# A change to a kernel

A Trainium2 kernel in raw Bass. Each change is traced through the code before it is run; then its result is given, and at the end why.

## The inputs

From the reference program:

~~~python
D_MODEL = 1024
BATCH = 1
SEQ = 256
DEPTH = 1
DEC_BATCH = 8
DEC_SEQ = 4
PAST_LEN = 256
PAGE_SIZE = 128
HEAD_DIM = 64
MIX_WIDTH = D_MODEL
SB_WIDTH = MIX_WIDTH // 2
NSA_WIDTH = MIX_WIDTH - SB_WIDTH
H_SB = SB_WIDTH // HEAD_DIM
H_NSA = NSA_WIDTH // HEAD_DIM
KV_GROUPS = 2
HPG = H_NSA // KV_GROUPS
COMP_BLOCK = 32
COMP_STRIDE = 16
COMP_HID = 128
SEL_BLOCK = 64
TOP_N = 8
WINDOW = 512
Q_BLOCK = 128
PEER_HEADS = 8
N_KEYS = 128
N_EXPERTS = N_KEYS * N_KEYS
PEER_TOPK = 16
D_KEY = 256
TOK_CHUNK = 256
ALPHA = (2.0 * DEPTH) ** 0.25
BETA = (8.0 * DEPTH) ** -0.25
LN_EPS = 1e-5
NEG = -1e30
FORCE = 1e4
SCALE = HEAD_DIM ** -0.5
OFF_SBKV = SB_WIDTH
OFF_QB = 3 * SB_WIDTH
OFF_NSAKV = OFF_QB + NSA_WIDTH
OFF_WIN = OFF_NSAKV + 4 * KV_GROUPS * HEAD_DIM
OFF_GATE = OFF_WIN + 2 * KV_GROUPS * HEAD_DIM
IN_COLS = OFF_GATE + 3 * H_NSA
kernel_name = 'hybrid_stickbreak_nsa_peer_step'
_drawn_inputs = setup_inputs
def setup_inputs(seed: int = 0) -> dict:
    key = jax.random.key(seed)
    ks = jax.random.split(key, 20)
    nrm = lambda k, shape, scale: jax.random.normal(k, shape, jnp.float32) * scale
    n_pages = PAST_LEN // PAGE_SIZE
    n_used = DEC_BATCH * n_pages
    n_pool = n_used + max(1, n_used // 4)
    win_buf = min(WINDOW, PAST_LEN)
    page_table = jax.random.permutation(ks[0], n_pool)[:n_used].reshape(DEC_BATCH, n_pages).astype(jnp.int32)
    return {
        'x_prompt': nrm(ks[1], (BATCH, SEQ, D_MODEL), 1.0),
        'x_sample': nrm(ks[2], (DEC_BATCH, DEC_SEQ, D_MODEL), 1.0),
        'cache_sb_kv': nrm(ks[3], (DEPTH, n_pool, PAGE_SIZE, 2, H_SB, HEAD_DIM), 1.0),
        'cache_nsa_kv': nrm(ks[4], (DEPTH, n_pool, PAGE_SIZE, 4, KV_GROUPS, HEAD_DIM), 1.0),
        'cache_win_kv': nrm(ks[5], (DEPTH, DEC_BATCH, win_buf, 2, KV_GROUPS, HEAD_DIM), 1.0),
        'page_table': page_table,
        'w_in': nrm(ks[6], (DEPTH, D_MODEL, IN_COLS), D_MODEL ** -0.5),
        'cmp_pe': nrm(ks[7], (DEPTH, 2, COMP_BLOCK, HEAD_DIM), 0.1),
        'cmp_w1': nrm(ks[8], (DEPTH, 2, COMP_BLOCK, HEAD_DIM, COMP_HID), (COMP_BLOCK * HEAD_DIM) ** -0.5),
        'cmp_w2': nrm(ks[9], (DEPTH, 2, COMP_HID, HEAD_DIM), COMP_HID ** -0.5),
        'mix_norm_g': 1.0 + nrm(ks[10], (DEPTH, MIX_WIDTH), 0.02),
        'w_out': nrm(ks[11], (DEPTH, MIX_WIDTH, D_MODEL), BETA * MIX_WIDTH ** -0.5),
        'ln1_g': 1.0 + nrm(ks[12], (DEPTH, D_MODEL), 0.02),
        'ln1_b': nrm(ks[13], (DEPTH, D_MODEL), 0.02),
        'peer_w_q': nrm(ks[14], (DEPTH, D_MODEL, PEER_HEADS * D_KEY), D_MODEL ** -0.5),
        'peer_sub_keys': nrm(ks[15], (DEPTH, PEER_HEADS, 2, N_KEYS, D_KEY // 2), (D_KEY // 2) ** -0.5),
        'peer_u': nrm(ks[16], (DEPTH, N_EXPERTS, D_MODEL), D_MODEL ** -0.5),
        'peer_v': nrm(ks[17], (DEPTH, N_EXPERTS, D_MODEL), BETA),
        'ln2_g': 1.0 + nrm(ks[18], (DEPTH, D_MODEL), 0.02),
        'ln2_b': nrm(ks[19], (DEPTH, D_MODEL), 0.02),
    }
def setup_inputs(seed=0):
    import zlib
    import numpy as np
    out = dict(_drawn_inputs(seed))
    spreads = {}
    factors = {}
    for name, (base, spread) in spreads.items():
        noise = np.random.default_rng([zlib.crc32(name.encode()), seed]).standard_normal(out[name].shape)
        drawn = base * np.exp(spread * noise) if base else spread * noise
        out[name] = __import__('jax').numpy.asarray(drawn.astype(out[name].dtype))
    for name, factor in factors.items():
        out[name] = (out[name] * factor).astype(out[name].dtype)
    return out
~~~

## The kernel

This version passes the check below. Parts that the changes do not touch are left out, as marked.

~~~python
from contextlib import ExitStack
import numpy as np
import concourse.bass as bass
from concourse import mybir
F32 = mybir.dt.float32
F32R = mybir.dt.float32r
I32 = mybir.dt.int32
U32 = mybir.dt.uint32
ALU = mybir.AluOpType
ACT = mybir.ActivationFunctionType
AX = mybir.AxisListType.X
D = 1024
KD = D // 128
TP = 256
NB = 8
TS = 4
T = TP + NB * TS
TOK = [(0, 128), (128, 128), (256, 32)]
PAST = 256
PAGES = NB * 2
HD = 64
# ... lines 22 to 25 left out
NC_ = 15
NSEQ = 1 + NB
ZT = 23
KA, VA, QB, CK, SK, SV, WK, WV, GT = 4, 8, 12, 16, 18, 19, 20, 21, 22
NE = 128
# ... lines 31 to 35 left out
def constants():
# ... lines 37 to 50 left out
    bias = np.zeros((128, 8, 2, NC_))
# ... lines 52 to 77 left out
    cb, ct = (col % 64) // 8, col % 4
# ... lines 79 to 86 left out
    order, at, parts = {}, 0, []
# ... lines 88 to 95 left out
NLIVE = sum(CONST[n][1] for n in ("ident", "ones", "iota", "rowoff", "rowlen"))
def trunk(nc, xT, w_in, w_gate, w_out, w_q, keysT, uT, v, w1, pe_cmp, w2, vecs, cache_sb, cache_nsa,
# ... lines 98 to 100 left out
    with ctx:
# ... lines 102 to 104 left out
        def at(name, shape, where, dt=F32):
            return nc.alloc_sbuf_tensor_at(name, [shape[0]] + list(shape[1:]), dt, offset=base + 4 * where)
        def bump(words):
            placed[0] += (words + 15) // 16 * 16
            return placed[0] - (words + 15) // 16 * 16
# ... lines 110 to 113 left out
            return n
        at_con = bump(NCONST)
# ... lines 116 to 122 stand in the diff
        at_w1 = bump(4096)
        rest = bump(256)
# ... lines 125 to 133 left out
        at_e = o + PAGES * 512
        sqb = kvs[:, 0:KD, 512:512 + T]
        o += PAGES * 1024
# ... lines 137 to 159 stand in the diff
        o += 256
        wg = at("wg", [128, KD, 24], o)
# ... lines 162 to 164 left out
        grow = at("grow", [128, 2, 3], o)
        gtmp = at("gtmp", [128, 2, 24], o + 16)
# ... lines 167 to 180 stand in the diff
        ptns = at("ptns", [32, 2, 256], at_w1 + 3072)
        ptcs = at("ptcs", [NC_, 256], at_w1 + 3584)
        ssc = at("ssc", [128, 2, NC_], at_w1 + 3840)
# ... lines 184 to 188 left out
        h_hi = at("h_hi", [128, KD, T], at_h, F32R)
        h_lo = at("h_lo", [128, KD, T], at_con + NLIVE, F32R)
# ... lines 191 to 215 left out
        gates = at("gates", [128, NE, T], at_a)
        u_out = at("u_out", [128, 2, T], at_x)
        slotT = at("slotT", [128, 3, T], at_x + 2 * T)
# ... lines 219 to 227 stand in the diff
        ps = ctx.enter_context(nc.psum_tensor("ps", [128, 8, 512], F32))
        def k(name, rows=128):
            a, n = CONST[name]
            return con[0:rows, a:a + n]
        def sem(name):
            return ctx.enter_context(nc.semaphore(name))
        con_in, small_in, pt_in, cmp_in, nsk_in, win_in, keys_in = map(
            sem, ("con_in", "small_in", "pt_in", "cmp_in", "nsk_in", "win_in", "keys_in"))
        x_in = [sem(f"x_in{q}") for q in range(4)]
        kv_in = [sem(f"kv_in{q}") for q in range(4)]
        x_h, x_l, o_h, o_l = map(sem, ("x_h", "x_l", "o_h", "o_l"))
# ... lines 239 to 245 stand in the diff
            "ss_half", "ss_qk", "ss_ln", "ss_sp", "ss_tri", "ss_arg", "ss_w", "ss_pv", "ss_o"))
        nc_qk, nc_s, nc_e, nc_p, nc_t, nc_pt = map(sem, ("nc_qk", "nc_s", "nc_e", "nc_p", "nc_t", "nc_pt"))
        np_qk, np_s, np_e, np_p, np_t, np_pt, np_pv, np_o = map(sem, (
            "np_qk", "np_s", "np_e", "np_p", "np_t", "np_pt", "np_pv", "np_o"))
        ns_qk, ns_r, ns_t, ns_s, ns_e, ns_p, ns_tb, ns_pt, ns_pv, ns_o = map(sem, (
            "ns_qk", "ns_r", "ns_t", "ns_s", "ns_e", "ns_p", "ns_tb", "ns_pt", "ns_pv", "ns_o"))
        rm_sq, rm_mm, rm_sd, rm_on = map(sem, ("rm_sq", "rm_mm", "rm_sd", "rm_on"))
        m_pre = sem("m_pre")
        ln_mm, ln_c, ln_sq, ln_v, ln_sd, ln_g, ln_h = map(sem, (
            "ln_mm", "ln_c", "ln_sq", "ln_v", "ln_sd", "ln_g", "ln_h"))
        h_h, h_l, q_sb, s_mm, s_sb = map(sem, ("h_h", "h_l", "q_sb", "s_mm", "s_sb"))
        part_hi, part_lo, w_mm = map(sem, ("part_hi", "part_lo", "w_mm"))
        rt_exp_in, rt_exp, rt_pick, rt_t, rt_slot = map(sem, ("rt_exp_in", "rt_exp", "rt_pick", "rt_t", "rt_slot"))
# ... lines 259 to 265 stand in the diff
        AT_OUT, AT_Q = N_IN, N_IN + N_OUT
        AT_U = AT_Q + N_Q
        AT_V = AT_U + NE
        def filled(n):
            return n % 4, 16 * (n // 4 + 1)
        U_ALONE = NE - T // 8
        def place(n):
            return n % 4 if n < AT_U + U_ALONE else 4 + n % 2
        block = ctx.enter_context(nc.Block())
        @block.sync
        def _(sp):
            def load(n, src):
                if n >= 4:
                    sp.wait_ge(part_lo, 2 * (n - 3))
                sp.dma_start(ring[:, n % 4, :], src).then_inc(full[n % 4], 16)
# ... lines 281 to 291 stand in the diff
                load(AT_Q + n, w_q[n])
            tile = lambda t, i, r: t[bass.ds(4 * i + r, 1)].rearrange("a p c -> (a p) c")
            def store(r, act_done, dst):
                sp.wait_ge(u_act, act_done)
                sp.dma_start(dst, u_out[:, r % 2, :]).then_inc(spill[r % 2], 16)
# ... lines 297 to 300 left out
            with sp.Fori(2, NE // 4) as i:
                for r in range(4):
                    sp.wait_ge(part_lo, 8 * i + 2 * (AT_U + r - 3))
                    sp.dma_start(ring[:, (AT_U + r) % 4, :], tile(uT, i, r)).then_inc(full[(AT_U + r) % 4], 16)
                    store(r, 4 * i + r - 1, tile(a_dram, i - 2 + r // 2, (r + 2) % 4))
# ... lines 306 to 317 stand in the diff
                    sp.dma_start(ring[:, (AT_V + r) % 4, :], tile(v, i, r)).then_inc(full[(AT_V + r) % 4], 16)
                    sp.wait_ge(y_l, 4 * i + r - 3)
                    sp.dma_start(a_in[:, r, :], tile(a_dram, i, r)).then_inc(a_full[r], 16)
            for c in range(0, KD, 2):
                sp.wait_ge(ln_h, c + 2)
                sp.dma_start(y_out[:, c:c + 2, :], sqb[:, c:c + 2, :]).then_inc(out_y, 16)
            sp.wait_ge(out_y, 16 * KD // 2)
            sp.wait_ge(out_kv, 32)
            sp.wait_ge(out_win, 48)
# ... lines 327 to 334 stand in the diff
            nc.gpsimd.memset(qbd_a[:, :, :, :], 0.0)
            nc.gpsimd.memset(qbd_b[:, :, :], 0.0).then_inc(zero_done, 1)
# ... lines 337 to 339 left out
            for n in range(PAGES):
                b, p = n // 2, n % 2
                pool.dma_start(cmpT[:, 2 + 2 * b:4 + 2 * b, :, 64 * p:64 * p + 64].rearrange("p g k n -> p (g k) n"),
                               src(cache_cmp, n).rearrange("a p g k n -> (a p) (g k) n")).then_inc(cmp_in, 16)
            pool.wait_ge(w_mm, 2 * N_IN)
# ... lines 345 to 350 left out
            pool.dma_start(kv_out[:, 0:8, :], zT[:, KA:KA + 8, :]).then_inc(out_kv, 16)
            pool.dma_start(kv_out[:, 8:14, :], zT[:, CK:CK + 6, :]).then_inc(out_kv, 16)
            pool.wait_ge(v_sb, 3)
# ... lines 354 to 357 left out
            pool.wait_ge(h_l, KD)
            pool.dma_start(keys[:, :, :], keysT).then_inc(keys_in, 16)
        @block.tensor
        def _(pe):
            mm = nc.tensor.matmul
            ident = k("ident")
            pe.sem_inc(g_mm, 2)
            def parts(slot, hi_, lo_, c, bank, start, stop):
                block_ = slice(c * 128, (c + 1) * 128)
                hi, lo = w_hi[slot][:, block_], w_lo[slot][:, block_]
# ... lines 368 to 375 stand in the diff
                    if kd % 4 == 3:
                        ins.then_inc(w_mm, 1)
                    between(kd)
# ... lines 379 to 393 stand in the diff
            ins.then_inc(gate_mm, 1)
            pe.wait_ge(con_in, 16)
            pe.wait_ge(z_sb, 4 + ZT)
            for tt, (t0, n) in enumerate(TOK):
                a, b = (4, 6, 0)[tt], (5, 7, 1)[tt]
                tok = slice(t0, t0 + n)
                for j in range(4):
                    nc.tensor.transpose(ps[0:n, a, j * 128:(j + 1) * 128], zT[:, VA + j, tok], ident)
                nc.tensor.transpose(ps[0:n, b, 0:128], zT[:, SV, tok], ident)
                nc.tensor.transpose(ps[0:n, b, 128:256], zT[:, WV, tok], ident)
# ... lines 404 to 438 stand in the diff
                hp, half = h // 2, slice((h % 2) * HD, (h % 2 + 1) * HD)
                b = 1 + h % 2
                mm(ps[:, b, 0:256], zT[half, KA + hp, 0:128], zT[half, hp, 0:256], start=True, stop=True)
                mm(ps[:, b, 256:384], zT[half, KA + hp, 128:256], zT[half, hp, 128:256],
                   start=True, stop=True).then_inc(sb_qk, 1)
            def sb_sums(h):
                pe.wait_ge(sb_sp, h + 1)
                if h >= 2:
                    pe.wait_ge(sb_arg, h - 1)
                b, x = 3 + h % 2, (h % 2) * 384
                mm(ps[:, b, 0:256], k("negtri"), sp_[:, x:x + 256], start=True, stop=False)
                mm(ps[:, b, 128:256], k("negones"), sp_[:, x + 256:x + 384], start=False, stop=False)
                mm(ps[:, b, 0:128], ident, k("block"), start=False, stop=True)
                mm(ps[:, b, 256:384], k("negtri"), sp_[:, x + 256:x + 384], start=True, stop=False)
                mm(ps[:, b, 256:384], ident, k("block"), start=False, stop=True).then_inc(sb_tri, 1)
            def sb_values(h):
# ... lines 455 to 460 left out
                mm(ps[half, b, 0:256], vnat[:, 0, hp, half], wb[:, x:x + 256], start=True, stop=False)
                mm(ps[half, b, 128:256], vnat[:, 1, hp, half], wb[:, x + 256:x + 384],
# ... lines 463 to 472 stand in the diff
                        c = p * 256 + hp * 64 + h * 8
                        ins = mm(ps[:, 0, c:c + 8], kvs[:, 2 * h + p, hp * 128:(hp + 1) * 128], qbd_a[:, hp, h, :],
# ... lines 475 to 503 left out
            pe.wait_ge(nsk_in, 16 * PAGES)
# ... lines 505 to 580 left out
            pe.wait_ge(ss_w, 1)
# ... lines 582 to 622 left out
            for w in range(2):
# ... lines 624 to 634 stand in the diff
                    ins = mm(ps[:, 0, 0:T], k("ones"), x[:, c, :], start=c == 0, stop=c == KD - 1)
                ins.then_inc(ln_mm, 1)
                for c in range(KD):
                    pe.wait_ge(ln_sq, KD * n + c + 1)
# ... lines 639 to 649 stand in the diff
                if tt:
# ... lines 651 to 673 left out
            with pe.Fori(0, T // 32) as i:
                for r in range(4):
                    def pair(kd):
# ... lines 677 to 686 left out
                        ins.then_inc(g_mm, 1)
# ... lines 688 to 690 left out
            pe.wait_ge(u_act, 4 + NE)
            def experts_down(r, lows, ready, start, stop):
                pe.wait_ge(y_l, ready)
                for c in range(KD):
                    if c % 4 == 0:
                        pe.wait_ge(part_lo, lows[c // 4])
                    ins = parts(4 + r % 2, y_hi[:, r % 2, :], y_lo[:, r % 2, :], c, c, start, stop)
                    if c % 4 == 3:
                        ins.then_inc(w_mm, 1)
# ... lines 700 to 708 left out
        def _(act):
            A = nc.scalar.activation
            done = [0]
            def link(ins):
                done[0] += 1
                ins.then_inc(act_link, 1)
                act.wait_ge(act_link, done[0])
            def high(ring_slot, arrived, slot, half=None, used=None):
                act.wait_ge(full[ring_slot], arrived)
                if used is not None:
                    act.wait_ge(w_mm, used)
                x = slice(0, D) if half is None else slice(half * D // 2, (half + 1) * D // 2)
                nc.scalar.copy(w_hi[slot][:, x], ring[:, ring_slot, x]).then_inc(part_hi, 2 if half is None else 1)
            def high_of(n, used=None):
                high(*filled(n), place(n), used=used)
            high_of(0)
            for c in range(KD):
                act.wait_ge(x_in[c // 2], 16)
                nc.scalar.copy(x_hi[:, c, :], xTs[:, c, :]).then_inc(x_h, 1)
# ... lines 728 to 730 left out
            with act.Fori(0, 4) as i:
                for r in range(4):
                    act.wait_ge(w_mm, 8 * i + 2 * (r + 1))
                    nc.scalar.copy(zT[:, bass.ds(4 * i + r, 1), :], ps[:, r:r + 1, 0:T]).then_inc(z_sb, 1)
                    high(r, 16 * i + 32, r)
            for c in range(16, N_IN):
                act.wait_ge(w_mm, 2 * (c + 1))
                nc.scalar.copy(zT[:, c, :], ps[:, c % 4, 0:T]).then_inc(z_sb, 1)
# ... lines 739 to 741 left out
            nc.scalar.copy(zT[0:24, GT, :], ps[0:24, 2, 0:T]).then_inc(z_sb, 1)
            for tt, (t0, n) in enumerate(TOK):
                a, b = (4, 6, 0)[tt], (5, 7, 1)[tt]
                act.wait_ge(v_mm, tt + 1)
                nc.scalar.copy(vnat[0:n, tt, 0:4, :], ps[0:n, a, :].rearrange("p (a b) -> p a b", b=128))
                nc.scalar.copy(vnat[0:n, tt, 4:6, :], ps[0:n, b, 0:256].rearrange("p (a b) -> p a b", b=128))
# ... lines 748 to 767 stand in the diff
                if h >= 2:
                    act.wait_ge(sb_arg, h - 1)
                nc.scalar.copy(zb[:, x], ps[:, 1 + h % 2, 0:384])
                ins = A(lb[:, x], ps[:, 1 + h % 2, 0:384], ACT.Abs)
                ins.then_inc(sb_zc, 1)
                act.wait_ge(sb_zc, h + 1)
                link(A(lb[:, x], lb[:, x], ACT.Exp, scale=-1.0))
                A(lb[:, x], lb[:, x], ACT.Ln, bias=1.0).then_inc(sb_ln, 1)
            def sb_exp(h):
                x = slice((h % 2) * 384, (h % 2) * 384 + 384)
                act.wait_ge(sb_arg, h + 1)
# ... lines 779 to 786 stand in the diff
            act.wait_ge(ss_qk, 1)
            act.wait_ge(sb_arg, 8)
            parts = ((slice(0, 128), slice(0, 512), 0), (slice(0, 32), slice(512, 768), 7))
# ... lines 790 to 799 left out
            A(sc_[:, :, :], sc_[:, :, :], ACT.Exp).then_inc(nc_e, 1)
# ... lines 801 to 804 left out
            ins.then_inc(ss_w, 1)
# ... lines 806 to 819 left out
            for n in range(8):
# ... lines 821 to 834 left out
                nc.scalar.copy(ptb[:, n % 2, :, :], ps[:, 4:6, 0:384]).then_inc(np_pt, 1)
            act.wait_ge(ns_tb, 1)
            nc.scalar.copy(ptss[:, :, :], ps[:, 2:4, :])
            nc.scalar.copy(ptns[:, :, :], ps[0:32, 0, :].rearrange("p (a b) -> p a b", b=256))
            nc.scalar.copy(ptcs[:, :], ps[0:NC_, 1, 0:256]).then_inc(ns_pt, 1)
# ... lines 840 to 846 stand in the diff
            act.wait_ge(rm_sd, 1)
            A(srow[:, :], srow[:, :], ACT.Sqrt).then_inc(rm_sd, 1)
            act.wait_ge(ns_o, 1)
            act.wait_ge(np_o, 4)
            for c in range(4, KD):
                A(sqb[:, c, :], oT[:, c, :], ACT.Square).then_inc(rm_sq, 1)
            for c in range(4):
                act.wait_ge(rm_on, c + 1)
                nc.scalar.copy(o_hi[:, c, :], oT[:, c, :]).then_inc(o_h, 1)
            act.wait_ge(rm_sd, 3)
            A(rrow[:, :], rrow[:, :], ACT.Sqrt).then_inc(rm_sd, 1)
# ... lines 858 to 867 stand in the diff
                    A(sqb[:, c, :], x[:, c, :], ACT.Square).then_inc(ln_sq, 1)
                act.wait_ge(ln_sd, 2 * n + 1)
                A(srow[:, :], srow[:, :], ACT.Sqrt).then_inc(ln_sd, 1)
                for c in range(KD):
                    act.wait_ge(ln_g, KD * n + c + 1)
                    A(out[:, c, :], x[:, c, :], ACT.Identity, bias=vec[:, b, c:c + 1]).then_inc(done, 1)
# ... lines 874 to 877 left out
            for m in range(N_Q):
                act.wait_ge(w_mm, 2 * (AT_Q + m + 1))
                nc.scalar.copy(qT[:, m, :], ps[:, m % 4, 0:T]).then_inc(q_sb, 1)
# ... lines 881 to 883 left out
            def gelu(i, r, first=0):
                act.wait_ge(w_mm, 8 * i + 2 * (AT_U + first + r + 1))
                if first + r >= 2:
                    act.wait_ge(spill[r % 2], 32 * i + 16 * ((first + r) // 2))
                A(u_out[:, r % 2, :], ps[:, r, 0:T], ACT.Gelu_apprx_tanh).then_inc(u_act, 1)
            def gelu_then_high(i, r, first=0):
                gelu(i, r, first)
                n = AT_U + first + r + 4
                slot, value = filled(n)
# ... lines 893 to 904 left out
            for tt, (t0, n) in enumerate(TOK):
                A(pick[0:n, tt, 2, :], pick[0:n, tt, 2, :], ACT.Exp).then_inc(rt_exp, 1)
            for r in range(8):
                if r == 4:
                    for c in range(3):
                        act.wait_ge(rt_t, c + 1)
                        nc.scalar.copy(slotT[:, c, :], ps[:, 4 + c, 0:T]).then_inc(rt_slot, 1)
# ... lines 912 to 915 left out
            with act.Fori(0, T // 32) as i:
                for r in range(4):
                    slot, value = filled(AT_U + U_ALONE + r + 2)
                    for half in range(2):
# ... lines 920 to 922 left out
                        act.wait_ge(g_mm, 16 * i + (2 + 4 * r + 2 * half + 2))
# ... lines 924 to 926 left out
            def high_y(r, ready, used=None):
                act.wait_ge(y_mul, ready)
                if used is not None:
                    act.wait_ge(w_mm, used)
                nc.scalar.copy(y_hi[:, r % 2, :], a_in[:, r % 4, :]).then_inc(y_h, 1)
            def highs_down(i, j):
                slot, value = filled(AT_V + j)
                used = 8 * i + 2 * (AT_V + j - 2)
# ... lines 935 to 942 stand in the diff
                for j in range(4, 8):
                    highs_down(i, j)
            norm_act(1, yT, 4, sqb, ln_h)
        @block.vector
        def _(dve):
            V = nc.vector
            done = [0]
            def link(ins):
                done[0] += 1
                ins.then_inc(dve_link, 1)
                dve.wait_ge(dve_link, done[0])
            def low(highs, ring_slot, slot, half=None):
                dve.wait_ge(part_hi, highs)
                x = slice(0, D) if half is None else slice(half * D // 2, (half + 1) * D // 2)
                V.tensor_tensor(w_lo[slot][:, x], ring[:, ring_slot, x], w_hi[slot][:, x].bitcast(F32),
                                ALU.subtract).then_inc(part_lo, 2 if half is None else 1)
            lows = [0]
            def low_next():
                n = lows[0]
                low(2 * (n + 1), n % 4, place(n))
                lows[0] = n + 1
            low_next()
            for c in range(KD):
                dve.wait_ge(x_h, c + 1)
                V.tensor_tensor(x_lo[:, c, :], xTs[:, c, :], x_hi[:, c, :].bitcast(F32), ALU.subtract).then_inc(x_l, 1)
# ... lines 968 to 979 stand in the diff
            for g in range(2):
                half = slice(g * HD, (g + 1) * HD)
                V.tensor_copy(qbd_a[half, :, :, g * 4:(g + 1) * 4],
                              zT[half, 0:4, TP:T].rearrange("p h (b t) -> p h b t", t=TS))
# ... lines 984 to 989 stand in the diff
                link(V.reciprocal(gnat[rows, tt, :], gnat[rows, tt, :]))
# ... lines 991 to 1004 left out
            for h in range(8):
# ... lines 1006 to 1011 left out
                V.tensor_tensor(ab[:, x:x + 384], zb[:, x:x + 384], ps[:, 3 + h % 2, 0:384],
                                ALU.add).then_inc(sb_arg, 1)
# ... lines 1014 to 1021 left out
            V.tensor_tensor(sp_[0:32, 512:768], sp_[0:32, 512:768], k("keepn", 32), ALU.mult).then_inc(ss_sp, 1)
# ... lines 1023 to 1035 left out
            V.tensor_tensor(ab[0:32, 512:768], zb[0:32, 512:768], ps[0:32, 4, 0:256], ALU.add).then_inc(ss_arg, 1)
# ... lines 1037 to 1063 left out
            def np_bias(n):
# ... lines 1065 to 1068 left out
                else:
                    dve.wait_ge(ckv_sb, 2)
# ... lines 1071 to 1118 left out
            for g in range(2):
                half = slice(g * HD, (g + 1) * HD)
# ... lines 1121 to 1129 stand in the diff
            for g in range(2):
                half = slice(g * HD, (g + 1) * HD)
                ins = V.tensor_copy(oT[half, 4:8, TP:T].rearrange("p r (b t) -> p b r t", t=TS),
# ... lines 1133 to 1137 left out
            def o_low(c):
                dve.wait_ge(o_h, c + 1)
                V.tensor_tensor(o_lo[:, c, :], oT[:, c, :], o_hi[:, c, :].bitcast(F32), ALU.subtract).then_inc(o_l, 1)
# ... lines 1141 to 1145 left out
            V.tensor_scalar(rrow[:, :], ps[:, 3, 0:T], 1.0 / 512, EPS, ALU.mult, ALU.add).then_inc(rm_sd, 1)
# ... lines 1147 to 1149 left out
            link(V.reciprocal(rrow[:, :], rrow[:, :]))
            for c in range(4, KD):
# ... lines 1152 to 1159 stand in the diff
                for c in range(KD):
                    V.tensor_tensor(x[:, c, :], x[:, c, :], srow[:, :], ALU.subtract).then_inc(ln_c, 1)
                dve.wait_ge(ln_v, n + 1)
                V.tensor_scalar(srow[:, :], ps[:, 1, 0:T], 1.0 / D, EPS, ALU.mult, ALU.add).then_inc(ln_sd, 1)
                dve.wait_ge(ln_sd, 2 * n + 2)
                link(V.reciprocal(rrow[:, :], srow[:, :]))
                for c in range(KD):
# ... lines 1167 to 1173 stand in the diff
                    low_next()
            norm(0, xTs, 1)
            for c in range(KD):
                dve.wait_ge(h_h, c + 1)
                V.scalar_tensor_tensor(h_lo[:, c, :], xTs[:, c, :], vec[:, 2, c:c + 1], h_hi[:, c, :].bitcast(F32),
                                       ALU.add, ALU.subtract).then_inc(h_l, 1)
            while lows[0] < AT_U + 4:
                low_next()
            for tt, (t0, n) in enumerate(TOK):
                R = slice(0, n)
                dve.wait_ge(s_sb, tt + 1)
                def top16(values, out, where):
                    link(V.max(out[:, 0:8], values))
                    V.max_index(where[:, 0:8], out[:, 0:8], values)
                    link(V.match_replace(values, out[:, 0:8], values, -3.0e38))
                    link(V.max(out[:, 8:16], values))
# ... lines 1190 to 1196 stand in the diff
                    w = ROWLEN[i]
                    V.tensor_tensor(cand[R, :, ROWOFF[i]:ROWOFF[i] + w], s2[:, :, 0:w],
                                    s1[:, :, i:i + 1].to_broadcast([n, 8, w]), ALU.add)
                V.tensor_tensor(cand[R, :, ROWOFF[5]:ROWOFF[8]].rearrange("p h (i j) -> p h i j", j=2),
                                s1[:, :, 5:8].unsqueeze(3).to_broadcast([n, 8, 3, 2]),
                                s2[:, :, 0:2].unsqueeze(2).to_broadcast([n, 8, 3, 2]), ALU.add)
                link(V.tensor_tensor(cand[R, :, ROWOFF[8]:NCAND], s1[:, :, 8:16],
# ... lines 1204 to 1221 stand in the diff
                pick_from(pick[R, tt, 0, :], dlt[R, :, 0, :].unsqueeze(2).to_broadcast(four))
# ... lines 1223 to 1228 stand in the diff
                pick_from(pick[R, tt, 1, :], dlt[R, :, 1, :].unsqueeze(2).to_broadcast(four))
            assert lows[0] <= AT_U + U_ALONE - 4
            while lows[0] < AT_U + U_ALONE - 4:
# ... lines 1232 to 1248 left out
            with dve.Fori(0, T // 32) as i:
                for r in range(4):
                    for q in range(4):
                        t0 = 8 * r + 2 * q
                        dve.wait_ge(g_mm, 16 * i + (4 * r + q + 1))
# ... lines 1254 to 1264 left out
            def weigh(r, j, arrived):
                dve.wait_ge(a_full[r], arrived)
                V.tensor_tensor(a_in[:, r, :].unsqueeze(1), a_in[:, r, :].unsqueeze(1), gates[:, j, :],
                                ALU.mult).then_inc(y_mul, 1)
            def low_y(r, ready):
                dve.wait_ge(y_h, ready)
                V.tensor_tensor(y_lo[:, r % 2, :], a_in[:, r % 4, :], y_hi[:, r % 2, :].bitcast(F32),
                                ALU.subtract).then_inc(y_l, 1)
# ... lines 1273 to 1287 left out
            with dve.Fori(1, NE // 4 - 1) as i:
                for r in range(4):
# ... lines 1290 to 1298 stand in the diff
                                       ALU.mult, ALU.add).then_inc(m_pre, 1)
            norm(1, yT, 3)
# ... lines 1301 to 1366 left out
~~~

## The check

Each version is built for the chip and then run in the instruction-level simulator with its race detector on. The run must end, and the outputs must be finite and agree with the reference within bounds. A version can fail by a data race, a semaphore race, a deadlock, NaN or inf, wrong values, a read of memory that it has not written, or a refusal by the build. The simulator fills memory that was never written with NaN and refuses most reads of bytes that still belong to an earlier tile.

## Change 1, to the kernel above

~~~diff
--- before.py
+++ after.py
@@ -116,7 +116,8 @@
         con = at("con", [128, NCONST], at_con)
         vec = at("vec", [128, 5, KD], bump(5 * KD))
         pt = at("pt", [1, PAGES], bump(PAGES), I32)
-        ring = at("ring", [128, 4, D], bump(4 * D))
+        at_ring = bump(4 * D)
+        ring = at("ring", [128, 4, D], at_ring)
         at_x = bump(KD * T)
         at_h = bump(KD * T)
         at_a = bump(NE * T)
@@ -137,23 +138,23 @@
         nsk = at("nsk", [128, PAGES, 256], o)
         o += PAGES * 256
         at_cmp = o
-        cmpT = at("cmpT", [128, 2 * NSEQ, 2, 128], o)
+        cmpT = at("cmpT", [128, 2 * NSEQ + 1, 2, 128], o)
         o_hi = at("o_hi", [128, KD, T], o, F32R)
         o_lo = at("o_lo", [128, KD, T], o + KD * T, F32R)
-        o += 2 * 2 * NSEQ * 128
+        pes = cmpT[:, 2 * NSEQ, :, :]
+        o += 2 * (2 * NSEQ + 1) * 128
         zT = at("zT", [128, ZT, T], o)
         spb = at("spb", [128, 2, 2, PAST + 32], o + VA * T)
         srow = at("srow", [128, T], o)
         rrow = at("rrow", [128, T], o + T)
         o += ZT * T
         oT = at("oT", [128, KD, T], o)
+        hdn = at("hdn", [128, 2, 2 * NSEQ * NC_], o)
         o += KD * T
         ckT = at("ckT", [128, NSEQ, NC_], o)
         o += 144
         cv = at("cv", [NC_, NSEQ, 128], o)
         o += NSEQ * 128
-        hdn = at("hdn", [128, 2, 2 * NSEQ * NC_], o)
-        o += 544
         qbd_a = at("qbd_a", [128, 4, NB, 8], o)
         o += 256
         qbd_b = at("qbd_b", [128, NB, 32], o)
@@ -167,14 +168,13 @@
         o += 64
         assert o <= at_a + NE * T, (o, at_a + NE * T)
         w1s = at("w1s", [128, 2, 16, 128], at_w1)
-        pes = at("pes", [128, 2, 16], rest)
         w2s = at("w2s", [128, 2, HD], rest + 32)
         cb = at("cb", [128, 2], rest + 160)
         gnat = at("gnat", [128, 3, 24], rest + 176)
-        zb = at("zb", [128, 768], at_cmp)
-        lb = at("lb", [128, 768], at_cmp + 768)
-        sp_ = at("sp_", [128, 768], at_cmp + 1536)
-        ab = at("ab", [128, 768], at_cmp + 2304)
+        zb = at("zb", [128, 768], at_ring)
+        lb = at("lb", [128, 768], at_ring + 768)
+        sp_ = at("sp_", [128, 768], at_ring + 1536)
+        ab = at("ab", [128, 768], at_ring + 2304)
         wb = at("wb", [128, 768], at_cmp + 3072)
         ptc = at("ptc", [NC_, 8, TP], at_cmp)
         sc_ = at("sc_", [128, 16, NC_], at_cmp + 3840)
@@ -219,9 +219,9 @@
         one_a = at("one_a", [128, 2, 2, 128], at_x + 5 * T)
         one_b = [at("one_b0", [128, 2, 128], at_x + 5 * T + 512), at("one_b1", [128, 2, 128], rest)]
         assert at_x + 5 * T + 768 <= at_h
-        a_in = at("a_in", [128, 4, T], at_x)
-        y_hi = at("y_hi", [128, 2, T], at_x + 4 * T, F32R)
-        y_lo = at("y_lo", [128, 2, T], at_x + 6 * T, F32R)
+        y_hi = at("y_hi", [128, 2, T], at_x, F32R)
+        y_lo = at("y_lo", [128, 2, T], at_x + 2 * T, F32R)
+        a_in = at("a_in", [128, 4, T], at_x + 4 * T)
         assert at_x + 8 * T <= at_h
         yT = at("yT", [128, KD, T], at_e)
         a_dram = nc.dram_tensor("activations", [NE, 128, T], F32, kind="Internal").ap()
@@ -239,7 +239,7 @@
         full = [sem(f"ring_full{r}") for r in range(4)]
         gate_mm, z_sb, v_mm, v_sb, gate_sb, q_ready, cmp_ready, zero_done = map(sem, (
             "gate_mm", "z_sb", "v_mm", "v_sb", "gate_sb", "q_ready", "cmp_ready", "zero_done"))
-        cb_mm, ch_mm, ch_sb, ckv_mm, ckv_sb = map(sem, ("cb_mm", "ch_mm", "ch_sb", "ckv_mm", "ckv_sb"))
+        pe_zero, ch_mm, ch_sb, ckv_mm, ckv_sb = map(sem, ("pe_zero", "ch_mm", "ch_sb", "ckv_mm", "ckv_sb"))
         sb_qk, sb_zc, sb_ln, sb_sp, sb_tri, sb_arg, sb_w, sb_pv, sb_o = map(sem, (
             "sb_qk", "sb_zc", "sb_ln", "sb_sp", "sb_tri", "sb_arg", "sb_w", "sb_pv", "sb_o"))
         ss_half, ss_qk, ss_ln, ss_sp, ss_tri, ss_arg, ss_w, ss_pv, ss_o = map(sem, (
@@ -259,7 +259,7 @@
         u_act, one_ready, g_mm, g_sb = map(sem, ("u_act", "one_ready", "g_mm", "g_sb"))
         spill = [sem(f"spill{r}") for r in range(2)]
         a_full = [sem(f"a_full{r}") for r in range(4)]
-        y_mul, y_h, y_l = map(sem, ("y_mul", "y_h", "y_l"))
+        y_mul, y_h, y_l, h_sum = map(sem, ("y_mul", "y_h", "y_l", "h_sum"))
         dve_link, act_link = map(sem, ("dve_link", "act_link"))
         out_y, out_kv, out_win = map(sem, ("out_y", "out_kv", "out_win"))
         N_IN, N_OUT, N_Q = GT, KD, 16
@@ -281,11 +281,11 @@
             load(0, w_in[0])
             for q in range(4):
                 sp.dma_start(xTs[:, 2 * q:2 * q + 2, :], xT[:, 2 * q:2 * q + 2, :]).then_inc(x_in[q], 16)
-            for n in range(1, 4):
+            for n in range(1, N_IN):
                 load(n, w_in[n])
-            sp.dma_start(con[:, :], consts).then_inc(con_in, 16)
-            for n in range(4, N_IN):
-                load(n, w_in[n])
+                if n == 8:
+                    sp.dma_start(con[:, :], consts).then_inc(con_in, 16)
+            sp.wait_ge(ss_w, 1)
             for n in range(N_OUT):
                 load(AT_OUT + n, w_out[n])
             for n in range(N_Q):
@@ -306,12 +306,15 @@
             for n in range(NE, NE + 6):
                 if n < NE + 4:
                     load(AT_U + n, v[n - NE])
+                if n == NE + 5:
+                    for r in range(2):
+                        sp.wait_ge(spill[r], 16 * 2)
+                    sp.wait_ge(g_mm, 2 + T // 2)
+                    for r in range(4):
+                        sp.dma_start(a_in[:, r, :], a_dram[r]).then_inc(a_full[r], 16)
                 store(n, 4 + n - 5, a_dram[n - 6])
             for r in range(2):
                 sp.wait_ge(spill[r], 16 * NE // 2)
-            sp.wait_ge(g_mm, 2 + T // 2)
-            for r in range(4):
-                sp.dma_start(a_in[:, r, :], a_dram[r]).then_inc(a_full[r], 16)
             with sp.Fori(1, NE // 4) as i:
                 for r in range(4):
                     sp.wait_ge(part_lo, 8 * i + 2 * (AT_V + r - 3))
@@ -327,8 +330,11 @@
         @block.gpsimd
         def _(pool):
             pool.dma_start(pt[:, :], page_table).then_inc(pt_in, 16)
+            pool.wait_ge(full[2], 16)
             pool.dma_start(w1s[:, :, :, :], w1).then_inc(small_in, 16)
-            pool.dma_start(pes[:, :, :], pe_cmp).then_inc(small_in, 16)
+            nc.gpsimd.memset(pes, 0.0).then_inc(pe_zero, 1)
+            pool.wait_ge(pe_zero, 1)
+            pool.dma_start(pes[:, :, 0:16], pe_cmp).then_inc(cmp_in, 16)
             pool.dma_start(w2s[:, :, :], w2).then_inc(small_in, 16)
             pool.dma_start(vec[:, :, :], vecs).then_inc(small_in, 16)
             pool.dma_start(wg[:, :, :], w_gate).then_inc(small_in, 16)
@@ -368,8 +374,10 @@
                 mm(ps[:, bank, 0:T], hi, hi_, start=start, stop=False)
                 mm(ps[:, bank, 0:T], hi, lo_, start=False, stop=False)
                 return mm(ps[:, bank, 0:T], lo, hi_, start=False, stop=stop)
-            def project(slot, x, bank, lows, between=lambda kd: None):
-                for kd in range(KD):
+            def project(slot, x, bank, lows, between=lambda kd: None, kds=range(KD), x_low=None):
+                for kd in kds:
+                    if x_low is not None:
+                        pe.wait_ge(x_low, kd + 1)
                     if kd % 4 == 0:
                         pe.wait_ge(part_lo, lows[kd // 4])
                     ins = parts(slot, x[0][:, kd, :], x[1][:, kd, :], kd, bank, kd == 0, kd == KD - 1)
@@ -379,15 +387,14 @@
             def halves(i, m):
                 return 8 * i + (2 * m + 1), 8 * i + (2 * m + 2)
             x_parts, o_parts, h_parts = (x_hi, x_lo), (o_hi, o_lo), (h_hi, h_lo)
-            pe.wait_ge(x_l, KD)
             with pe.Fori(0, 5) as i:
                 for r in range(4):
                     pe.wait_ge(z_sb, 4 * i + r + 1)
-                    project(r, x_parts, r, halves(i, r))
+                    project(r, x_parts, r, halves(i, r), x_low=None if r else x_l)
             for c in range(20, N_IN):
                 pe.wait_ge(z_sb, c + 1)
                 project(c % 4, x_parts, c % 4, halves(0, c))
-            pe.wait_ge(small_in, 16 * 5)
+            pe.wait_ge(small_in, 16 * 4)
             pe.wait_ge(z_sb, GT + 1)
             for kd in range(KD):
                 ins = mm(ps[0:24, 2, 0:T], wg[:, kd, :], xTs[:, kd, :], start=kd == 0, stop=kd == KD - 1)
@@ -404,35 +411,8 @@
                 if tt == 2:
                     nc.tensor.transpose(ps[0:n, b, 256:384], zT[:, WK, tok], ident)
                 nc.tensor.transpose(ps[0:n, b, 384:408], zT[0:24, GT, tok], ident[0:24, 0:24]).then_inc(v_mm, 1)
-            for j in range(2):
-                for m in range(16):
-                    ins = mm(ps[:, 2, j:j + 1], w1s[:, j, m, :], pes[:, j, m:m + 1], start=m == 0, stop=m == 15)
-            ins.then_inc(cb_mm, 1)
-            pe.wait_ge(cmp_ready, 1)
-            pe.wait_ge(cmp_in, 16 * PAGES)
-            for j in range(2):
-                for m in range(16):
-                    blocks = cmpT[:, :, j, m:m + 8 * (NC_ - 1) + 1:8]
-                    ins = mm(ps[:, 3 + j, 0:2 * NSEQ * NC_], w1s[:, j, m, :], blocks, start=m == 0, stop=m == 15)
-                ins.then_inc(ch_mm, 1)
-                if j == 0:
-                    pe.wait_ge(v_sb, 1)
-            pe.wait_ge(ch_sb, 1)
+            pe.wait_ge(q_ready, 1)
             pe.wait_ge(v_sb, 3)
-            hd = hdn[:, :, :].rearrange("p j (s g n) -> p j s g n", g=2, n=NC_)
-            for g in range(2):
-                ins = mm(ps[g * HD:(g + 1) * HD, 5, 0:NSEQ * NC_], w2s[:, 0, :], hd[:, 0, :, g, :],
-                         start=True, stop=True)
-            ins.then_inc(ckv_mm, 1)
-            pe.wait_ge(ch_sb, 2)
-            for s in range(NSEQ):
-                for g in range(2):
-                    c = (s % 4) * 128 + g * HD
-                    ins = mm(ps[0:NC_, (6, 7, 0)[s // 4], c:c + HD], hd[:, 1, s, g, :], w2s[:, 1, :],
-                             start=True, stop=True)
-            ins.then_inc(ckv_mm, 1)
-            pe.wait_ge(q_ready, 1)
-            pe.wait_ge(ckv_sb, 2)
             def sb_scores(h):
                 if h >= 2:
                     pe.wait_ge(sb_zc, h - 1)
@@ -463,10 +443,33 @@
                    start=False, stop=True).then_inc(sb_pv, 1)
             sb_scores(0)
             sb_scores(1)
-            sb_sums(0)
+            pe.wait_ge(cmp_ready, 1)
+            pe.wait_ge(cmp_in, 16 * (PAGES + 1))
+            for j in range(2):
+                for m in range(16):
+                    blocks = cmpT[:, :, j, m:m + 8 * (NC_ - 1) + 1:8]
+                    ins = mm(ps[:, 5 + j, 0:(2 * NSEQ + 1) * NC_], w1s[:, j, m, :], blocks, start=m == 0, stop=m == 15)
+                ins.then_inc(ch_mm, 1)
+                if j == 0:
+                    sb_sums(0)
+            pe.wait_ge(ch_sb, 1)
+            hd = hdn[:, :, :].rearrange("p j (s g n) -> p j s g n", g=2, n=NC_)
+            for g in range(2):
+                ins = mm(ps[g * HD:(g + 1) * HD, 7, 0:NSEQ * NC_], w2s[:, 0, :], hd[:, 0, :, g, :],
+                         start=True, stop=True)
+            ins.then_inc(ckv_mm, 1)
+            pe.wait_ge(ch_sb, 2)
+            for s in range(NSEQ):
+                for g in range(2):
+                    c = (s % 4) * 128 + g * HD
+                    ins = mm(ps[0:NC_, (0, 5, 6)[s // 4], c:c + HD], hd[:, 1, s, g, :], w2s[:, 1, :],
+                             start=True, stop=True)
+            ins.then_inc(ckv_mm, 1)
             for h in range(8):
                 if h + 2 < 8:
                     sb_scores(h + 2)
+                if h == 0:
+                    pe.wait_ge(ckv_sb, 2)
                 pe.wait_ge(kv_in[h // 2], 64)
                 for p in range(2):
                     for hp in range(4):
@@ -624,11 +627,12 @@
                 ins = nc.tensor.transpose(ps[:, 6, w * 128:(w + 1) * 128], os_[:, w, :], ident)
             ins.then_inc(ns_t, 1)
             rms_sums(1)
-            pe.wait_ge(o_l, KD)
-            for c in range(KD):
-                if c >= 4:
-                    pe.wait_ge(m_pre, c - 3)
-                project(place(AT_OUT + c), o_parts, 4 + c % 4, halves(0, AT_OUT + c))
+            for kds in (range(4), range(4, KD)):
+                for c in range(4):
+                    project(place(AT_OUT + c), o_parts, 4 + c, halves(0, AT_OUT + c), kds=kds, x_low=o_l)
+            for c in range(4, KD):
+                pe.wait_ge(m_pre, c - 3)
+                project(place(AT_OUT + c), o_parts, c, halves(0, AT_OUT + c))
             def norm_sums(n, x):
                 for c in range(KD):
                     pe.wait_ge(m_pre, KD * n + c + 1)
@@ -639,11 +643,10 @@
                     ins = mm(ps[:, 1, 0:T], k("ones"), sqb[:, c, :], start=c == 0, stop=c == KD - 1)
                 ins.then_inc(ln_v, 1)
             norm_sums(0, xTs)
-            pe.wait_ge(h_l, KD)
             with pe.Fori(0, N_Q // 4) as i:
                 for r in range(4):
                     pe.wait_ge(q_sb, 4 * i + r + 1)
-                    project((AT_Q + r) % 4, h_parts, r, halves(i, AT_Q + r))
+                    project((AT_Q + r) % 4, h_parts, r, halves(i, AT_Q + r), x_low=None if r else h_l)
             pe.wait_ge(keys_in, 16)
             pe.wait_ge(q_sb, 4 + 16)
             for tt, (t0, n) in enumerate(TOK):
@@ -748,20 +751,6 @@
                 if tt == 2:
                     nc.scalar.copy(knat[:, :], ps[0:n, b, 256:384])
                 A(gnat[0:n, tt, :], ps[0:n, b, 384:408], ACT.Exp, scale=-1.0).then_inc(v_sb, 1)
-            act.wait_ge(cb_mm, 1)
-            link(nc.scalar.copy(cb[:, :], ps[:, 2, 0:2]))
-            for j in range(2):
-                act.wait_ge(ch_mm, j + 1)
-                A(hdn[:, j, :], ps[:, 3 + j, 0:2 * NSEQ * NC_], ACT.Gelu_apprx_tanh,
-                  bias=cb[:, j:j + 1]).then_inc(ch_sb, 1)
-            act.wait_ge(ckv_mm, 1)
-            nc.scalar.copy(ckT[:, :, :], ps[:, 5, 0:NSEQ * NC_].rearrange("p (s n) -> p s n", n=NC_)).then_inc(ckv_sb, 1)
-            act.wait_ge(ckv_mm, 2)
-            for m in range(3):
-                w = min(4, NSEQ - 4 * m)
-                ins = nc.scalar.copy(cv[:, 4 * m:4 * m + w, :],
-                                     ps[0:NC_, (6, 7, 0)[m], 0:w * 128].rearrange("p (s n) -> p s n", n=128))
-            ins.then_inc(ckv_sb, 1)
             def sb_soft(h):
                 x = slice((h % 2) * 384, (h % 2) * 384 + 384)
                 act.wait_ge(sb_qk, h + 1)
@@ -779,8 +768,25 @@
                 if h >= 2:
                     act.wait_ge(sb_pv, h - 1)
                 A(wb[:, x], ab[:, x], ACT.Exp).then_inc(sb_w, 1)
+            def hidden(j):
+                act.wait_ge(ch_mm, j + 1)
+                link(nc.scalar.copy(cb[:, j:j + 1], ps[:, 5 + j, 2 * NSEQ * NC_:2 * NSEQ * NC_ + 1]))
+                A(hdn[:, j, :], ps[:, 5 + j, 0:2 * NSEQ * NC_], ACT.Gelu_apprx_tanh,
+                  bias=cb[:, j:j + 1]).then_inc(ch_sb, 1)
             sb_soft(0)
-            for h in range(8):
+            sb_soft(1)
+            hidden(0)
+            hidden(1)
+            act.wait_ge(ckv_mm, 1)
+            nc.scalar.copy(ckT[:, :, :], ps[:, 7, 0:NSEQ * NC_].rearrange("p (s n) -> p s n", n=NC_)).then_inc(ckv_sb, 1)
+            act.wait_ge(ckv_mm, 2)
+            for m in range(3):
+                w = min(4, NSEQ - 4 * m)
+                ins = nc.scalar.copy(cv[:, 4 * m:4 * m + w, :],
+                                     ps[0:NC_, (0, 5, 6)[m], 0:w * 128].rearrange("p (s n) -> p s n", n=128))
+            ins.then_inc(ckv_sb, 1)
+            sb_exp(0)
+            for h in range(1, 8):
                 if h + 1 < 8:
                     sb_soft(h + 1)
                 sb_exp(h)
@@ -840,7 +846,7 @@
             act.wait_ge(ss_o, 1)
             for c in range(4):
                 A(sqb[:, c, :], oT[:, c, :], ACT.Square).then_inc(rm_sq, 1)
-            for n in range(AT_OUT, AT_OUT + 2):
+            for n in range(AT_OUT, AT_OUT + 4):
                 high_of(n)
             act.wait_ge(ns_pv, 1)
             nc.scalar.copy(os_[:, :, :], ps[:, 4:6, 0:128]).then_inc(ns_r, 1)
@@ -858,10 +864,8 @@
             for c in range(4, KD):
                 act.wait_ge(rm_on, c + 1)
                 nc.scalar.copy(o_hi[:, c, :], oT[:, c, :]).then_inc(o_h, 1)
-            for n in range(AT_OUT + 2, AT_OUT + 4):
-                high_of(n)
             for n in range(AT_OUT, AT_Q):
-                high_of(n + 4, 2 * (n + 1))
+                high_of(n + 4, 2 * AT_OUT + 4 + n - AT_OUT + 1 if n < AT_OUT + 4 else 2 * (n + 1))
             def norm_act(n, x, b, out, done):
                 for c in range(KD):
                     act.wait_ge(ln_c, KD * n + c + 1)
@@ -935,8 +939,9 @@
                 high(slot, 16 * i + value, 4 + j % 2, 0, used + 1)
                 high_y(j, 4 * i + j + 1, used + 2)
                 high(slot, 16 * i + value, 4 + j % 2, 1, used + 2)
-            high_y(0, 1)
-            high_y(1, 2)
+            for j in range(2):
+                act.wait_ge(spill[j], 16 * NE // 2)
+                high_y(j, j + 1)
             for j in range(2, 4):
                 highs_down(0, j)
             with act.Fori(0, NE // 4 - 1) as i:
@@ -968,12 +973,6 @@
             while lows[0] < N_IN:
                 low_next()
             dve.wait_ge(z_sb, 4 + ZT)
-            for g in range(2):
-                for par in range(2):
-                    for j in range(2):
-                        ins = V.tensor_copy(cmpT[par * HD:(par + 1) * HD, g, j, :],
-                                            zT[g * HD:(g + 1) * HD, CK + j, par:TP:2])
-            ins.then_inc(cmp_ready, 1)
             link(V.tensor_scalar(zT[:, 0:4, :], zT[:, 0:4, :], SCALE, None, ALU.mult))
             link(V.tensor_scalar(zT[:, QB:QB + 4, :], zT[:, QB:QB + 4, :], SCALE, None, ALU.mult))
             dve.wait_ge(zero_done, 1)
@@ -984,6 +983,12 @@
                 ins = V.tensor_copy(qbd_b[half, :, g * 16:(g + 1) * 16].rearrange("p b (r t) -> p b r t", t=TS),
                                     zT[half, QB:QB + 4, TP:T].rearrange("p r (b t) -> p b r t", t=TS))
             ins.then_inc(q_ready, 1)
+            for g in range(2):
+                for par in range(2):
+                    for j in range(2):
+                        ins = V.tensor_copy(cmpT[par * HD:(par + 1) * HD, g, j, :],
+                                            zT[g * HD:(g + 1) * HD, CK + j, par:TP:2])
+            ins.then_inc(cmp_ready, 1)
             dve.wait_ge(v_sb, 3)
             for rows, tt in ((slice(0, 128), slice(0, 2)), (slice(0, 32), slice(2, 3))):
                 link(V.tensor_scalar(gnat[rows, tt, :], gnat[rows, tt, :], 1.0, None, ALU.add))
@@ -1121,9 +1126,9 @@
                 ins = V.tensor_copy(oT[half, 0:4, TP:T].rearrange("p h (b t) -> p h b t", t=TS),
                                     ps[half, 7, 0:256].rearrange("p (h b g t) -> p h b g t", h=4, b=NB, g=2)[:, :, :, g, :])
             ins.then_inc(ss_o, 1)
-            low_next()
-            low_next()
-            dve.wait_ge(small_in, 16 * 5)
+            for q in range(4):
+                low_next()
+            dve.wait_ge(small_in, 16 * 4)
             dve.wait_ge(rm_mm, 1)
             V.tensor_scalar(srow[:, :], ps[:, 7, 0:T], 1.0 / 512, EPS, ALU.mult, ALU.add).then_inc(rm_sd, 1)
             dve.wait_ge(ns_t, 1)
@@ -1152,8 +1157,6 @@
                 scaled(c)
             for c in range(3, KD):
                 o_low(c)
-            for q in range(2):
-                low_next()
             def norm(n, x, g):
                 dve.wait_ge(ln_mm, n + 1)
                 link(V.tensor_scalar(srow[:, :], ps[:, 0, 0:T], 1.0 / D, None, ALU.mult))
@@ -1167,7 +1170,7 @@
                     V.scalar_tensor_tensor(x[:, c, :], x[:, c, :], vec[:, g, c:c + 1], rrow[:, :],
                                            ALU.mult, ALU.mult).then_inc(ln_g, 1)
             for c in range(KD):
-                dve.wait_ge(w_mm, 2 * (AT_OUT + c + 1))
+                dve.wait_ge(w_mm, 2 * AT_OUT + (4 + c + 1 if c < 4 else 2 * (c + 1)))
                 V.scalar_tensor_tensor(xTs[:, c, :], xTs[:, c, :], ALPHA, ps[:, 4 + c % 4, 0:T],
                                        ALU.mult, ALU.add).then_inc(m_pre, 1)
                 if c < KD - 1:
@@ -1190,7 +1193,8 @@
                     link(V.max_index(where[:, 8:16], out[:, 8:16], values))
                 for c in range(16):
                     top16(sT[R, tt, c, :], val[R, c // 2, c % 2, :], idx[R, c // 2, c % 2, :])
-                    low_next()
+                    if c % 4:
+                        low_next()
                 link(V.tensor_copy(idf[R, :, :, :], idx[R, :, :, :]))
                 s1, s2 = val[R, :, 0, :], val[R, :, 1, :]
                 for i in range(5):
@@ -1204,18 +1208,21 @@
                                      s2[:, :, 0:1].to_broadcast([n, 8, 8]), ALU.add))
                 for h in range(8):
                     top16(cand[R, h, :], topv[R, h, :], pos[R, h, :])
-                    low_next()
+                    if h % 4:
+                        low_next()
                 V.tensor_tensor(pick[R, tt, 2, :].rearrange("p (h k) -> p h k", k=TOPK), topv[R, :, :],
                                 topv[R, :, 0:1].to_broadcast([n, 8, TOPK]), ALU.subtract).then_inc(rt_exp_in, 1)
                 link(V.tensor_copy(posf[R, :], pos[R, :, :].rearrange("p h k -> p (h k)")))
                 V.tensor_copy(dlt[R, :, :, 0:1], idf[R, :, :, 0:1])
                 link(V.tensor_tensor(dlt[R, :, :, 1:TOPK], idf[R, :, :, 1:TOPK], idf[R, :, :, 0:TOPK - 1], ALU.subtract))
                 many = [n, 8 * TOPK, TOPK]
+                low_next()
                 link(V.tensor_tensor(step[R, :, :], posf[R, :].unsqueeze(2).to_broadcast(many),
                                      k("rowoff")[R, :].unsqueeze(1).to_broadcast(many), ALU.is_ge))
                 def pick_from(out, steps):
                     link(V.tensor_tensor(prod[R, :, :].rearrange("p (h k) i -> p h k i", k=TOPK),
                                          step[R, :, :].rearrange("p (h k) i -> p h k i", k=TOPK), steps, ALU.mult))
+                    low_next()
                     link(V.tensor_reduce(out, prod[R, :, :], AX, ALU.add))
                 four = [n, 8, TOPK, TOPK]
                 low_next()
@@ -1223,6 +1230,7 @@
                 low_next()
                 pick_from(rowo[R, :], k("rowlen")[R, :].unsqueeze(1).unsqueeze(1).to_broadcast(four))
                 link(V.tensor_tensor(posf[R, :], posf[R, :], rowo[R, :], ALU.subtract))
+                low_next()
                 link(V.tensor_tensor(step[R, :, :], posf[R, :].unsqueeze(2).to_broadcast(many),
                                      k("iota")[R, 0:TOPK].unsqueeze(1).to_broadcast(many), ALU.is_ge))
                 low_next()
@@ -1290,9 +1298,10 @@
                     lows_down(i, r)
             for r in range(4):
                 lows_down(0, NE - 4 + r, r < 3)
-            V.tensor_tensor(yT[:, :, :], h_hi[:, :, :].bitcast(F32), h_lo[:, :, :].bitcast(F32), ALU.add
-                            ).then_inc(y_mul, 1)
-            dve.wait_ge(y_mul, NE + 1)
+                c = slice(2 * r, 2 * r + 2)
+                V.tensor_tensor(yT[:, c, :], h_hi[:, c, :].bitcast(F32), h_lo[:, c, :].bitcast(F32), ALU.add
+                                ).then_inc(h_sum, 1)
+            dve.wait_ge(h_sum, 4)
             for c in range(KD):
                 dve.wait_ge(w_mm, 2 * (AT_V + NE) - 1 + c // 4)
                 V.scalar_tensor_tensor(yT[:, c, :], yT[:, c, :], ALPHA, ps[:, c, 0:T],
~~~

### Trace

1. Hunks in order.
   - `at_ring` is named; cmpT gains group 18, named `pes`; hdn moves onto oT; zb, lb, sp_ and ab move from cmpT into the ring.
   - y_hi and y_lo move to at_x and a_in to at_x + 4T.
   - `cb_mm` becomes `pe_zero`; `h_sum` is new.
   - Sync loads con after w_in tile 8 and waits `ss_w` before w_out; the first a_in loads move ahead of the last store.
   - Pool waits `full[2]`, zeroes pes, then loads it on `cmp_in`.
   - PE gets `x_low` waits; compression goes inside the stick-breaking stage (banks 5, 6, 7, 0); w_out is split by kd.
   - ACT gets `hidden`, earlier highs and new `used` values.
   - DVE swaps q_ready with cmp_ready, moves lows, and splits the yT sum.

2. Bias column. `blocks` is [128, 19, 15], 285 columns, inside one bank. Column 270 is group 18, n = 0, index m, so over m = 0..15 it sums w1s[:, j, m] with pes[:, j, m]. Other columns of group 18 reach index 15 + 112 = 127; is that written? The memset covers all 128, `pool.wait_ge(pe_zero, 1)` precedes the DMA into 0:16, and PE waits `cmp_in` for 16 * 17. Page loads write groups 2 to 17 and DVE writes 0 and 1. Every byte has a writer.

3. `small_in`. Its increments are w1, w2, vec and wg, four of them. Both printed waits are 16*4. The counts agree.

4. Ring overlay. zb..ab fill words 0 to 3071, slots 0 to 2. Can ACT write zb while a low still reads tiles 20 or 21? PE has waited `part_lo` for every w_in tile before `sb_qk`, and ACT waits `sb_qk`. At the other end, tile 22 goes to slot 2 only after `ss_w`. That increment is ACT's exponential after `ss_arg`, which DVE raises after its printed zb read, itself after PE's sp_ sums. Printed uses are ordered; uses in left-out lines cannot be judged.

5. hdn in oT words 0 to 539. The first oT value comes after `sb_pv`, raised by a PE matmul behind both ckv groups in PE order. The Trainium skill's TensorE page says matmuls start and complete in program order, so hdn is read before oT is written.

6. Banks. Scores 0 and 1 use banks 1 and 2; `v_sb` 3 and the gate copy behind `z_sb` free them. Compression uses 5 and 6, sums(0) uses 3. Keys use 7 after `ch_sb` 1. The values use 0, 5 and 6 after `ch_sb` 2, when ACT has read both 5 and 6. Stage scores use bank 0 only after `ckv_sb` 2, raised by ACT's last cv copy. scores(2) precedes that wait but goes to bank 1, behind `sb_zc` 1. No two engines meet in a bank.

7. Is there a cycle? ACT runs soft(0), soft(1), hidden(0), hidden(1). hidden(1) needs `ch_mm` 2, behind sums(0), which needs `sb_sp` 1 from DVE, which needs `sb_ln` 1 from soft(0), already issued. DVE then waits sums(0), which PE reaches. exp(0) follows the cv copies; afterwards the order soft(2), exp(1) is the same as the old loop. wb lies inside cmpT, but exp(0) is after `ckv_mm` 2, when cmpT has been read. It drains.

8. Split w_out. Before it w_mm is 44. The first pass (kd 0..3, c 0..3) takes it to 48, the second to 52. Tile 22 is finished at 49, tile 25 at 52. ACT's `used` gives 44 + 4 + 0 + 1 = 49 up to 52; n = 26 gives 54, the end of c = 4. DVE waits 49 + c for c < 4, then 54 at c = 4 and 60 at c = 7. Banks stay 4 to 7, with `start` only at kd 0. In the first pass o_l waits are 1 to 4, in the second 5 to 8. The c = 4 pass needs m_pre 1 and low 26, whose high needs only w_mm 49.

9. Do the weaker waits let PE overwrite banks 6 or 7 while DVE still reads them? The bank 7 read raises `rm_sd`, which leads through the scaling to `o_h` and `o_l`. The bank 6 copies raise `ns_o`, which ACT awaits before squares that feed `rms_sums(1)`, ahead of the projection. The early highs of tiles 24 and 25 use slots 0 and 1, last read by tiles 20 and 21. Where those slots lie is in left-out lines, so a foreign alias there stays open.

10. x_l and h_l. For r = 0 all eight kd are waited on every trip, so r = 1..3 follow on PE with all eight low parts done. Norm banks 0 and 1 were read before the values that lead to h_l.

11. a_in now covers 4T..8T: slotT row 2, one_a and one_b0. The load waits g_mm 146, which is 2 + 9 * 16, every gate matmul. Its sources are tiles 0 to 3, two stores per spill semaphore, 32 each; gelu waits for a store before its buffer is reused, so these increments are serial. Does placing this before store 127 hang? gelu 127 needs tile 125 stored, issued at n = 131; all loads through NE + 3 are already issued. Nothing printed makes g_mm need store 127.

12. y_hi lies on u_out slot for slot. `high_y(j, j + 1)` is preceded by spill[j] ≥ 1024 = 64 stores * 16, so the last DMA read is over. y_lo covers slotT rows 0 and 1, written after y_h, hence after y_mul, a_full and g_mm.

13. yT spans words 8192 to 10495 of at_a, gates 28 to 36. The sums run among the weighs of experts 125 to 127, and DVE's `y_h` waits, behind ACT's `y_mul` waits, put them after those gates' reads. Four `h_sum` increments are awaited before the in-place update. `y_mul` keeps its NE count.

14. Lows in routing: 12 + 6 in the top16 loops instead of 24, plus two placed directly and one per pick_from. The total does not grow beyond the old one, and the `while` finishes the rest. hdn's 544 words going, less the 256 that pes adds to cmpT, lower the running offset `o` by 288 words net.

15. `full[2]` ≥ 16 on Pool: tile 6 is issued only after `part_lo` 6, behind tile 2's arrival, so only tile 2 can meet that wait first.

16. No printed line shows a fault. The riskiest new access is y_hi over u_out while DMA reads it, closed by `act.wait_ge(spill[j], 16 * NE // 2)`. What remains is the unseen placement of weight slots 0 and 1 and of later zb uses. The forecast is a pass.

Verdict before the run: it passes the check (chance of passing: 77 in 100).

### Result

The version passed the check.

## Why change 1 passed

A near version read memory that it had not written, or went out of bounds:

~~~text
RuntimeError: Attempt to read data for sbuf tensor cmpT_59 (id: 16) accessed memory that's potentially conflicting with
  - zb_80 (line 106, 
~~~

From that version to this one:

~~~diff
--- before.py
+++ after.py
@@ -117,5 +117,6 @@
         vec = at("vec", [128, 5, KD], bump(5 * KD))
         pt = at("pt", [1, PAGES], bump(PAGES), I32)
-        ring = at("ring", [128, 4, D], bump(4 * D))
+        at_ring = bump(4 * D)
+        ring = at("ring", [128, 4, D], at_ring)
         at_x = bump(KD * T)
         at_h = bump(KD * T)
@@ -171,8 +172,8 @@
         cb = at("cb", [128, 2], rest + 160)
         gnat = at("gnat", [128, 3, 24], rest + 176)
-        zb = at("zb", [128, 768], at_cmp)
-        lb = at("lb", [128, 768], at_cmp + 768)
-        sp_ = at("sp_", [128, 768], at_cmp + 1536)
-        ab = at("ab", [128, 768], at_cmp + 2304)
+        zb = at("zb", [128, 768], at_ring)
+        lb = at("lb", [128, 768], at_ring + 768)
+        sp_ = at("sp_", [128, 768], at_ring + 1536)
+        ab = at("ab", [128, 768], at_ring + 2304)
         wb = at("wb", [128, 768], at_cmp + 3072)
         ptc = at("ptc", [NC_, 8, TP], at_cmp)
@@ -259,5 +260,5 @@
         spill = [sem(f"spill{r}") for r in range(2)]
         a_full = [sem(f"a_full{r}") for r in range(4)]
-        y_mul, y_h, y_l = map(sem, ("y_mul", "y_h", "y_l"))
+        y_mul, y_h, y_l, h_sum = map(sem, ("y_mul", "y_h", "y_l", "h_sum"))
         dve_link, act_link = map(sem, ("dve_link", "act_link"))
         out_y, out_kv, out_win = map(sem, ("out_y", "out_kv", "out_win"))
@@ -285,4 +286,5 @@
                 if n == 8:
                     sp.dma_start(con[:, :], consts).then_inc(con_in, 16)
+            sp.wait_ge(ss_w, 1)
             for n in range(N_OUT):
                 load(AT_OUT + n, w_out[n])
@@ -1299,6 +1301,6 @@
                 c = slice(2 * r, 2 * r + 2)
                 V.tensor_tensor(yT[:, c, :], h_hi[:, c, :].bitcast(F32), h_lo[:, c, :].bitcast(F32), ALU.add
-                                ).then_inc(y_mul, 1)
-            dve.wait_ge(y_mul, NE + 4)
+                                ).then_inc(h_sum, 1)
+            dve.wait_ge(h_sum, 4)
             for c in range(KD):
                 dve.wait_ge(w_mm, 2 * (AT_V + NE) - 1 + c // 4)
~~~

The change moves the compression matmuls, which read `cmpT`, behind `sb_scores(0)` and `sb_scores(1)`. ACT can therefore run `sb_soft(0)`, which writes `zb`, as soon as `sb_qk` rises, and nothing holds that write back until PE has read `cmpT`. In the old kernel PE's `pe.wait_ge(ckv_sb, 2)` stood before the first scores, so the two could share bytes.

The near version kept `zb` at `at_cmp`. Its 768 words cover groups 0 to 2 of `cmpT`, at 256 words a group, and its message names a read of `cmpT` conflicting with `zb`. Here `zb = at("zb", [128, 768], at_ring)` and its three neighbours take 3072 words of the ring, slots 0 to 2. `wb` stays inside `cmpT`, but `sb_exp(0)` follows `act.wait_ge(ckv_mm, 2)`.

The ring is then kept safe at its end by `sp.wait_ge(ss_w, 1)`. Tile 22 lands in slot 2, over the end of `sp_` and all of `ab`, and without that line its load would wait only for `part_lo` 38 (not run). At the start, `sb_qk` lies behind PE's `part_lo` waits for every `w_in` tile.

The rule, that two engines' accesses to the same bytes, at least one of them a write, need a semaphore order, rests on the skill's independent engines.

On a chip. No chip run of this version is shown, and a pass in the simulator leaves that open.

The trace in hindsight. The forecast was right. Step 4 decided it: it orders the moved scratch at both ends of its new place, and step 7 orders `wb`, which stays in `cmpT`. The trace never tested the old overlap of `zb` with `cmpT` as a hazard, though step 1 lists the move, and its last step named `y_hi` over `u_out` as the riskiest access. Step 4 rests in part on the left-out lines around `ss_w`, step 5 on those that first write `oT`, step 7 on DVE's `sb_sp` lines and step 13 on the start of `kvs`. The pass settles, for this simulated run, the doubts left in steps 9 and 16 about weight slots 0 and 1 and later uses of `zb`.

To carry over. When matmuls are moved later among another stage's work, check every scratch buffer of that stage that shares bytes with their operands; when scratch moves into a load ring, check the wait before the ring's next load.
